# A change to a kernel

A Trainium2 kernel in raw Bass. Each change is traced through the code before it is run; then its result is given, and at the end why.

## The inputs

From the reference program:

~~~python
D_MODEL = 1024
BATCH = 1
SEQ = 1024
DEPTH = 1
N_Q_HEADS = 8
N_KV_HEADS = 2
HEAD_DIM = 64
WINDOW = 128
ATTN_BLOCK = WINDOW
ROPE_THETA = 10000.0
MLSTM_HEADS = 4
MLSTM_HEAD_DIM = 128
MLSTM_CHUNK = 64
CONV_WIDTH = 4
D_FF = -(-8 * D_MODEL // (3 * 256)) * 256
NORM_EPS = 1e-6
ATTN_Q_WIDTH = N_Q_HEADS * HEAD_DIM
ATTN_KV_WIDTH = N_KV_HEADS * HEAD_DIM
MLSTM_WIDTH = MLSTM_HEADS * MLSTM_HEAD_DIM
IN_SPLIT_SIZES = (ATTN_Q_WIDTH, ATTN_KV_WIDTH, ATTN_KV_WIDTH,
                  MLSTM_WIDTH, MLSTM_WIDTH, MLSTM_WIDTH, MLSTM_WIDTH,
                  MLSTM_HEADS, MLSTM_HEADS, D_MODEL, D_MODEL)
IN_WIDTH = sum(IN_SPLIT_SIZES)
RET_HEADS = 8
DSA_HEADS = 8
RET_WIDTH = RET_HEADS * HEAD_DIM
DSA_WIDTH = DSA_HEADS * HEAD_DIM
MIX_WIDTH = RET_WIDTH + DSA_WIDTH
IDX_HEADS = 8
IDX_DIM = 64
TOPK_MAX = 256
RET_CHUNK = 128
Q_BLOCK = 128
D_FF_2 = 2816
CONV_WIDTH_2 = 3
EPS = 1e-6
_drawn_inputs = setup_inputs
def setup_inputs(seed=0):
    out = dict(first_inputs(seed))
    for name, value in second_inputs(seed + 1).items():
        if name != "x":
            out[name + "_2"] = value
    return out
def setup_inputs(seed=0):
    import zlib
    import numpy as np
    out = dict(_drawn_inputs(seed))
    spreads = {}
    factors = {'conv_b': 8.0,
     'attn_sinks': 7.722,
     'mix_norm_post_2': 4.027,
     'ffn_norm_pre_2': 3.753,
     'ffn_norm_post_2': 5.511,
     'conv_b_2': 7.57}
    for name, (base, spread) in spreads.items():
        noise = np.random.default_rng([zlib.crc32(name.encode()), seed]).standard_normal(out[name].shape)
        drawn = base * np.exp(spread * noise) if base else spread * noise
        out[name] = __import__('jax').numpy.asarray(drawn.astype(out[name].dtype))
    for name, factor in factors.items():
        out[name] = (out[name] * factor).astype(out[name].dtype)
    return out
~~~

## The kernel

This version passes the check below. Parts that the changes do not touch are left out, as marked.

~~~python
import itertools
import numpy as np
from contextlib import ExitStack
import concourse.bass as bass
from concourse import mybir
F32 = mybir.dt.float32
R32 = mybir.dt.float32r
I32 = mybir.dt.int32
ALU = mybir.AluOpType
ACT = mybir.ActivationFunctionType
AX = mybir.AxisListType
P = 128
SEQ = 1024
D = 1024
TB = SEQ // P
# ... lines 16 to 19 left out
QH, KVH, HD = 8, 2, 64
MH, MD = 4, 128
# ... lines 22 to 26 left out
RH = 8
# ... lines 28 to 33 left out
        self.eng, self.sem, self.base, self.k, self.i, self.per = eng, sem, 0, 0, None, 0
# ... lines 35 to 45 left out
        at = self.base + self.k
# ... lines 47 to 51 left out
    def sem(self, name):
        self.n += 1
        self.sems.append(self.nc.alloc_semaphore(name=f"{name}_{self.n}"))
        return self.sems[-1]
# ... lines 56 to 59 left out
    def lay(self, kb, name, shape, dt=F32):
        self.n += 1
        return self.nc.alloc_sbuf_tensor_at(f"sb_{name}_{self.n}", shape, dt, offset=self.base + int(kb * 1024))
    def sb(self, scope, name, shape, dt=F32):
        at = self.cursor
# ... lines 65 to 70 left out
    core.cursor = min(core.cursor, at)
# ... lines 72 to 76 left out
class Halves:
# ... lines 78 to 80 left out
    def half(self, k, hf):
# ... lines 82 to 88 left out
def copy(nc, out, x, cst):
    one = cst["ones"][:, 0:1]
    one = one if len(x.shape) == 2 else one.unsqueeze(2)
    return nc.gpsimd.tensor_tensor(out, x, one.to_broadcast(list(x.shape)), ALU.mult)
def in_chunks(eng, round_, chain=None, per=0):
# ... lines 94 to 100 left out
class Opening:
# ... lines 102 to 104 left out
        self.core, self.nc, self.loads, self.rest = core, core.nc, loads, rest
        self.modc, self.cst, self.col, self.hm_gain, self.h, self.ms, self.angles = modc, cst, col, hm_gain, h, ms, angles
        lay = core.lay
# ... lines 108 to 130 left out
        for dst, src in self.loads:
# ... lines 132 to 142 left out
        for dst, src in self.rest:
            sp.dma_start(dst, src).then_inc(self.rest_got, 16)
        sp.wait_ge(self.rest_got, 16 * len(self.rest))
    def tensor(self, pe):
        nc, ps = self.nc, self.core.ps
# ... lines 148 to 154 left out
                    last = nc.tensor.transpose(ps[:, 2 + n % 6, t * P:(t + 1) * P], self.x[hf][:, t, n % KD * P:(n % KD + 1) * P], self.cst["ident"])
                last.then_inc(self.turned, 1)
        def sums(j):
# ... lines 158 to 171 left out
        nc, modc, ps, col = self.nc, self.modc, self.core.ps, self.col
        chain = Chain(dve, self.own)
# ... lines 174 to 207 left out
    def scalar(self, act, split):
# ... lines 209 to 218 left out
        def keep(hf):
            for n in range(hf * KD, hf * KD + KD):
                act.wait_ge(self.turned, n + 1)
                nc.scalar.activation(self.part(n)[0], self.core.ps[:, 2 + n % 6, :], ACT.Copy).then_inc(self.kept, 1)
# ... lines 223 to 233 left out
    def gpsimd(self, pool):
        nc, ms, rs = self.nc, self.ms, self.rs
        pool.wait_ge(self.const_got, 16 * len(self.loads))
        for half in range(2):
            at = slice(4 * half, 4 * half + 4)
            pool.wait_ge(self.squared, 4 * half + 4)
            nc.gpsimd.tensor_scalar(rs[:, at], ms[:, at], EPS, 1.0, ALU.add, ALU.mult).then_inc(self.root, 1)
            pool.wait_ge(self.root, 2 * half + 1)
# ... lines 242 to 248 left out
        for m, n in enumerate(self.POOLED):
            x, part = self.part(n)
            k = n % KD
            pool.wait_ge(self.kept, n + 1)
# ... lines 253 to 259 left out
        self.core, self.wt, self.acc, self.modc, self.cst, self.col = core, wt, acc, modc, cst, col
# ... lines 261 to 297 left out
class Angles:
    def __init__(self, core, scope, cst, pos, cos, sin, zeros):
        self.nc, self.cst, self.pos, self.cos, self.sin, self.zeros = core.nc, cst, pos, cos, sin, zeros
# ... lines 301 to 327 left out
    def sines(self, act):
        act.wait_ge(self.reduced, 1)
        for half in range(2):
            part = slice(half * HD // 2, (half + 1) * HD // 2)
            self.nc.scalar.activation(self.cos[:, :, part], self.rest[:, 0], ACT.Sin).then_inc(self.waves, 1)
            self.nc.scalar.activation(self.sin[:, :, part], self.rest[:, 1], ACT.Sin, scale=(-1.0, 1.0)[half]).then_inc(self.waves, 1)
# ... lines 334 to 514 left out
        self.core, self.nc, self.raw, self.w, self.src, self.h = core, core.nc, raw, w, src, h
# ... lines 516 to 528 left out
class Gates:
    def __init__(self, core, places, if_rows, b_i, b_f, cst, lane, b, gcol, dec, v_ones):
        self.core, self.nc, self.cst, self.if_rows, self.b_i, self.b_f = core, core.nc, cst, if_rows, b_i, b_f
# ... lines 532 to 534 left out
        small = core.lay(places[5], "gate_small", [MH, 3 * TB])
        self.mprev, self.last_less, self.dec_row = (small[:, n * TB:(n + 1) * TB] for n in range(3))
        (self.turned, self.abs_ready, self.exp_out, self.ln_done, self.rows_ready, self.exp_done, self.g_turned) = (core.sem(n) for n in (
# ... lines 538 to 546 left out
    def turn_out(self, pe):
        pe.wait_ge(self.exp_done, 4)
# ... lines 549 to 587 left out
        for q, at in enumerate(LANES):
# ... lines 589 to 597 left out
    def exps(self, act):
        nc, lane = self.nc, self.lane
        act.wait_ge(self.rows_ready, 1)
        nc.scalar.activation(lane[LANES[1]:LANES[1] + MH, :], self.f_row[:, :], ACT.Exp).then_inc(self.exp_done, 1)
        nc.scalar.activation(lane[LANES[2]:LANES[2] + MH, :], self.logf[:, :], ACT.Exp).then_inc(self.exp_done, 1)
        nc.scalar.activation(lane[LANES[3]:LANES[3] + MH, :], self.a_row[:, :], ACT.Exp).then_inc(self.exp_done, 1)
        nc.scalar.activation(self.dec_row, self.dec_row, ACT.Exp).then_inc(self.exp_done, 1)
def window_phase(core, at, h, wv, qT, kT, v, sink, yaT, taps, conv_bias, qkT, soT, gates_of, cst):
    nc, lay = core.nc, core.lay
# ... lines 607 to 612 left out
    pT, ob = lay(at["pT"], "probs_T", [P, 2, 4, P]), lay(at["pT"] + 4, "out_rows", [P, 8, HD])
    masks = lay(at["mask"], "masks", [P, 2, 2 * P])
    small = lay(at["mask"] + 2, "small", [P, 6, 2, 4])
    mx, neg, sd, es, den, part = (small[:, n] for n in range(6))
    gates = gates_of()
    w_got = [core.sem("w_got0"), core.sem("w_got1")]
    (mm_done, base_done, taps_done, silu_done, o_done, hi_done, split_done, s_done, s_read, neg_ready, sunk, exp_done, t_done, t_out_act, t_out_dve,
     pv_done, o_read, ot_done, ya_out, own, passed) = (core.sem(n) for n in (
        "tile_done", "base_done", "taps_done", "silu_done", "o_done", "hi_done", "split_done", "s_done", "s_read", "neg_ready", "sunk", "exp_done",
        "t_done", "t_out_act", "t_out_dve", "pv_done", "o_read", "ot_done", "ya_out", "own", "passed"))
    ps = lambda j: core.ps[:, 2 * j:2 * j + 2, :].rearrange("p b n -> p (b n)")
    column = lambda m: OFF_MQK + m * P if m < n_qk else OFF_MO + (m - n_qk) * P if m < M else OFF_GA
    with nc.Block() as block:
# ... lines 626 to 641 left out
        def _(pe):
# ... lines 643 to 656 left out
            def scores(u):
# ... lines 658 to 665 left out
                last.then_inc(s_done, 1)
            def turn(u):
                pe.wait_ge(exp_done, 5 * u + 5)
# ... lines 669 to 674 left out
                        last = nc.tensor.transpose(core.ps[:, 6 + c, j * P:(j + 1) * P], pr[:, u % 2, j, c * P:(c + 1) * P], cst["ident"])
                last.then_inc(t_done, 1)
            def outputs(u):
                n, g = u // 2, u % 2
                pe.wait_ge(t_out_act, u + 1)
                pe.wait_ge(t_out_dve, u + 1)
# ... lines 681 to 684 left out
                last.then_inc(pv_done, 1)
            def turn_outputs(n):
                pe.wait_ge(o_read, 2 * n + 2)
                for j in range(4):
                    last = nc.tensor.transpose(core.ps[:, 7, j * P:(j + 1) * P], ob[:, 2 * j:2 * j + 2, :], cst["ident"])
                last.then_inc(ot_done, 1)
# ... lines 691 to 714 left out
        def _(dve):
# ... lines 716 to 720 left out
            def maximum(u):
                n, g = u // 2, u % 2
                dve.wait_ge(s_done, u + 1)
                if u >= 2:
                    dve.wait_ge(exp_done, 5 * u - 5)
# ... lines 726 to 731 left out
                nc.vector.tensor_scalar(neg[:, g], mx[:, g], -1.0, None, ALU.mult).then_inc(neg_ready, 1)
                nc.vector.tensor_tensor(sd[:, g], sink[:, g], mx[:, g], ALU.subtract).then_inc(sunk, 1)
            def turned_out(u):
                dve.wait_ge(t_done, u + 1)
                nc.vector.tensor_copy(pT[:, 1], core.ps[:, 7, :]).then_inc(t_out_dve, 1)
                g = u % 2
                dve.wait_ge(exp_done, 5 * u + 5)
                chain(nc.vector.tensor_tensor(den[:, g], den[:, g], es[:, g], ALU.add))
                chain(nc.vector.reciprocal(part[:, g], den[:, g]))
            def scaled(u):
                n, g = u // 2, u % 2
                dve.wait_ge(pv_done, u + 1)
                if n:
                    dve.wait_ge(ot_done, n)
                o = ob[:, 4 * g:4 * g + 4, :].rearrange("p (q a) e -> p a q e", q=2)
                src = core.ps[:, 6, 0:4 * HD].rearrange("p (a q e) -> p a q e", a=2, q=2)
                r = part[:, g].rearrange("p (a q) -> p a q", a=2).unsqueeze(3).to_broadcast([P, 2, 2, HD])
                nc.vector.tensor_tensor(o, src, r, ALU.mult).then_inc(o_read, 1)
# ... lines 750 to 770 left out
        def _(act):
            def exponents(u):
                g = u % 2
                act.wait_ge(neg_ready, u + 1)
                if u >= 2:
                    act.wait_ge(t_done, u - 1)
                    act.wait_ge(o_read, u - 1)
                for j in range(4):
                    nc.scalar.activation(pr[:, g, j], sc[:, g, j], ACT.Exp, bias=neg[:, g, j:j + 1],
                                         accum_out=den[:, g, j:j + 1]).then_inc(exp_done, 1)
                act.wait_ge(sunk, u + 1)
                nc.scalar.activation(es[:, g], sd[:, g], ACT.Exp).then_inc(exp_done, 1)
            def turned_out(u):
                act.wait_ge(t_done, u + 1)
                if u:
                    act.wait_ge(pv_done, u)
                nc.scalar.activation(pT[:, 0], core.ps[:, 6, :], ACT.Copy).then_inc(t_out_act, 1)
            def outputs(n):
                act.wait_ge(ot_done, n + 1)
# ... lines 790 to 826 left out
def recurrent_phase(core, at, h, wv, wba, wbm, qT, kT, v, R, gcol, dec, yaT, soT, w_norm, ya, ym, mT, spill, next_w, cst):
    nc, lay = core.nc, core.lay
# ... lines 829 to 837 left out
    den = lay(at["work"] + 12.125, "den", [P, MH])
    sq, small = lay(at["sq"], "square", [P, MH, MD]), lay(at["sq"] + 2, "head_sums", [P, 2, MH])
# ... lines 840 to 854 left out
    with nc.Block() as block:
# ... lines 856 to 893 left out
        def _(pool):
# ... lines 895 to 907 left out
            def root(n):
                pool.wait_ge(sums, n + 1)
# ... lines 910 to 925 left out
        def _(pe):
# ... lines 927 to 937 left out
            def opening(n):
# ... lines 939 to 950 left out
                last.then_inc(s_done, 1)
# ... lines 952 to 954 left out
                    last = nc.tensor.transpose(core.ps[:, 4, hd * MD:(hd + 1) * MD], kT[:, hd, n * L:(n + 1) * L], cst["ident"])
# ... lines 956 to 982 left out
                    last = nc.tensor.transpose(core.ps[:, 2, hd * MD:(hd + 1) * MD], v[:, n, hd, 0:MD], cst["ident"])
# ... lines 984 to 1013 left out
        def _(dve):
# ... lines 1015 to 1024 left out
            def weighted(n):
                dve.wait_ge(s_done, n + 1)
# ... lines 1027 to 1053 left out
            def centre(n):
                chain(nc.vector.reduce_sum(mean, hrow(n), AX.X))
                chain(nc.vector.tensor_scalar(mean, mean, 1.0 / MD, None, ALU.mult))
                nc.vector.tensor_tensor(hrow(n), hrow(n), mean.unsqueeze(2).to_broadcast([P, MH, MD]), ALU.subtract).then_inc(centred, 1)
            def variance(n):
# ... lines 1059 to 1062 left out
                nc.vector.tensor_scalar(var, var, 1.0 / MD, EPS, ALU.mult, ALU.add).then_inc(sums, 1)
            def normed(n):
                dve.wait_ge(rooted, n + 1)
                dve.wait_ge(centred, n + 1)
                nc.vector.tensor_tensor(hrow(n), hrow(n), var.unsqueeze(2).to_broadcast([P, MH, MD]), ALU.mult).then_inc(rows_ready, 1)
# ... lines 1068 to 1116 left out
        def _(act):
# ... lines 1118 to 1142 left out
            def square(n):
                act.wait_ge(centred, n + 1)
                if n:
                    act.wait_ge(sums, n)
# ... lines 1147 to 1171 left out
class Up:
    CONV, UNITS = 2, 2
    def __init__(self, core, at, h, wg, wu, spill, late, next_w, conv=None):
        self.core, self.nc, self.h, self.sources, self.spill, self.late, self.conv = core, core.nc, h, (wg, wu), spill, late, conv
        base, more_at = at
        lay = core.lay
# ... lines 1178 to 1187 left out
        self.sums = [Pair(lay(base + a, f"h_sum_hi{n}", [P, 4, HALF], R32), lay(base + a + 8, f"h_sum_lo{n}", [P, 4, HALF], R32))
                     for n, a in enumerate((0, 32, 48))]
# ... lines 1190 to 1288 left out
        at = i * 14 + (7 * s + p + 1)
        pool.wait_ge(self.pair_hi, at)
        a, b, op = self.factors(s, p)
        src = a if op is None else self.tmp[:, (5 * s + p) % 2, :].rearrange("p (k c) -> p k c", c=P)
        self.nc.gpsimd.tensor_tensor(self.wp.lo[:, p], src, self.wp.hi[:, p].bitcast(F32), ALU.subtract).then_inc(self.pair_lo, 1)
    def pool(self, pool, closing, following):
# ... lines 1295 to 1302 left out
        nc.gpsimd.tensor_scalar(self.units[:, 0], closing.cst["ident"], 1.0, 0.0, ALU.mult, ALU.add)
        nc.gpsimd.tensor_scalar(self.units[:, 1], closing.cst["ident"], -1.0, 0.0, ALU.mult, ALU.add).then_inc(self.units_made, 1)
# ... lines 1305 to 1337 left out
        nc, core, h = self.nc, self.core, self.h
# ... lines 1339 to 1542 left out
        chain = Chain(dve, self.own)
# ... lines 1544 to 1556 left out
        def old(i, j, before=lambda: None):
# ... lines 1558 to 1651 left out
class Closing:
    BANKS = [0, 1, 2, 3, 4, 5, 6, 7, 0, 1, 2, 3, 6, 7, 1, 3]
    def __init__(self, core, at, tile, kt, wv, gain, mix, x_dram, out_dram, cst, h=None, h_gain=None, h_shift=None, late_banks=(5, 7, 1, 3), first=(), acts=None, before=None):
        self.core, self.nc, self.tile, self.kt, self.wv, self.gain, self.mix = core, core.nc, tile, kt, wv, gain, mix
        self.x_dram, self.out_dram, self.cst, self.h, self.h_gain, self.h_shift = x_dram, out_dram, cst, h, h_gain, h_shift
        lay = core.lay
# ... lines 1658 to 1660 left out
        self.late_banks, self.first, self.acts, self.before = late_banks, first, acts, before
# ... lines 1662 to 1666 left out
        small = lay(at["small"] + 2, "sums", [P, 5 * TB])
# ... lines 1668 to 1720 left out
        src, a, raw, w = self.parts(u)
# ... lines 1722 to 1738 left out
        src, a, raw, w = self.parts(u)
# ... lines 1740 to 1742 left out
        src, a, raw, w = self.parts(u)
# ... lines 1744 to 1786 left out
    def store(self, sp, half):
        for t in range(4 * half, 4 * half + 4):
            sp.wait_ge(self.x_done, t + 1)
            sp.dma_start(self.out_dram[0, t * P:(t + 1) * P, :], self.mix[:, t, :]).then_inc(self.stored[half], 16)
# ... lines 1791 to 1835 left out
    def turn_bank(self, n):
        return 4 + n % 2 if n < KD else self.late_banks[n % len(self.late_banks)]
    def turn(self, pe, n):
        half, ring = (0, 2) if n < KD else (1, len(self.late_banks))
        if n % KD == 0:
            pe.wait_ge(self.y_ready, 4 * half + 4)
# ... lines 1842 to 1873 left out
    def diagonals(self, pool):
        wide = [P, KD, P]
        self.nc.gpsimd.tensor_tensor(self.diag[:, :].rearrange("p (k c) -> p k c", c=P), self.cst["ident"].unsqueeze(1).to_broadcast(wide),
                                     self.gain.unsqueeze(2).to_broadcast(wide), ALU.mult).then_inc(self.diag_ready, 1)
# ... lines 1878 to 1885 left out
                nc.vector.tensor_scalar(self.mix[:, 0, k * P:(k + 1) * P], self.cst["ident"], self.gain[:, k:k + 1], None,
                                        ALU.mult).then_inc(self.diag_ready, 1)
# ... lines 1888 to 1923 left out
    def square(self, act, i):
# ... lines 1925 to 1928 left out
        self.nc.scalar.activation(self.junk[:, 0:HALF], self.core.ps[:, self.BANKS[i], :], ACT.Square, scale=D ** -0.5,
                                  accum_out=self.ssq[:, t, c:c + 1]).then_inc(self.squared, 1)
    def new_square(self, act, t):
        act.wait_ge(self.x_done, t + 1)
        act.wait_ge(self.squared, self.new_square_no(t) - 1)
        self.nc.scalar.activation(self.junk[:, :], self.mix[:, t, :], ACT.Square, scale=D ** -0.5,
                                  accum_out=self.ms[:, t:t + 1]).then_inc(self.squared, 1)
# ... lines 1936 to 1978 left out
    def norm_roots(self, pool, chain, half):
        nc, at = self.nc, slice(4 * half, 4 * half + 4)
        pool.wait_ge(self.squared, self.new_square_no(4 * half + 3))
        chain(nc.gpsimd.tensor_scalar(self.rs2[:, at], self.ms[:, at], EPS, 1.0, ALU.add, ALU.mult))
        nc.gpsimd.tensor_tensor(self.rs2[:, at], self.rs2[:, at], self.cst["minus_half"][:, 0:4], ALU.pow).then_inc(self.rooted, 1)
    def high(self, pool, n):
        pool.wait_ge(self.val_ready, n + 1)
        self.nc.gpsimd.tensor_scalar(self.h.half(n % KD, n // KD).hi, self.value(n), 1.0, 0.0, ALU.mult, ALU.add).then_inc(self.hi_made, 1)
    def pool(self, pool, ahead=None):
        kt = self.kt
        chain = Chain(pool, self.summed)
# ... lines 1990 to 2065 left out
def scores_phase(core, stage, closing, h, wv, base, tables, tables_dram, cos, sin, cst, k_hi, k_lo, av, iw, bias, first_raw, first_w):
    nc, lay = core.nc, core.lay
# ... lines 2068 to 2083 left out
    bank = lambda n: (0, 2, 1)[n % 3]
# ... lines 2085 to 2088 left out
    turn_bank = lambda m: (3, 4, 5)[m % 3] if m < 12 else 3
# ... lines 2090 to 2098 left out
    with nc.Block() as block:
# ... lines 2100 to 2123 left out
        def _(pe):
# ... lines 2125 to 2158 left out
                        last = nc.tensor.transpose(core.ps[:, at, j * P:(j + 1) * P], rs[:, t % 2, j * P:(j + 1) * P], cst["ident"])
# ... lines 2160 to 2162 left out
                        last = nc.tensor.transpose(core.ps[:, at, q * P:(q + 1) * P], q_rows[:, 4 * a + q, :, :].bitcast(F32), cst["ident"])
                last.then_inc(turned, 1)
            def unit(n):
# ... lines 2166 to 2178 left out
                last.then_inc(s_done, 1)
# ... lines 2180 to 2331 left out
        def _(act):
# ... lines 2333 to 2355 left out
            def copies(t):
                n = number[S_, t]
                act.wait_ge(dve_read, n + 1)
                nc.scalar.activation(av[:, t, :], core.ps[:, bank(n), HD:2 * HD], ACT.Copy).then_inc(act_read, 1)
                nc.scalar.activation(iw[:, t, :], core.ps[:, bank(n), 3 * HD:WS], ACT.Copy, scale=TINY).then_inc(act_read, 1)
            def relu(n):
                t, q = units[n]
                act.wait_ge(s_done, n + 1)
# ... lines 2364 to 2439 left out
class TopK:
    def __init__(self, core, scope, bias, tops):
        self.core, self.nc, self.bias, self.tops = core, core.nc, bias, tops
# ... lines 2443 to 2446 left out
        at = core.cursor
# ... lines 2448 to 2471 left out
    def cut_rows(self, act):
        for j in range(NP_):
            act.wait_ge(self.signed, j + 1)
            high = self.rows(j).bitcast(mybir.dt.bfloat16).rearrange("p (n two) -> p n two", two=2)[:, :, 1:2]
            self.nc.scalar.activation(mask_of(self.tops, j).unsqueeze(2), high, ACT.Copy).then_inc(self.cut, 1)
    def compared(self, j, n):
        return mask_of(self.tops, j) if n < TOP_STEPS else self.rows(j)
    def compare(self, dve, chain, n, group):
        nc, at, cols = self.nc, self.value(self.cand), slice(group.start, group.stop)
# ... lines 2481 to 2485 left out
        for j in group:
            if j not in SUMMED:
                chain.note(nc.vector.tensor_scalar(mask_of(self.masks, j), self.compared(j, n), at[:, j:j + 1], 0.0, ALU.is_ge, ALU.add,
                                                   accum_out=self.cnt[:, j:j + 1]))
        if n < BITS - 1:
            chain.note(nc.vector.tensor_scalar(self.later[:, cols], self.cand[:, cols], 1 << (BITS - 2 - n), None, ALU.bitwise_or))
    def count(self, act, n):
        for m, j in enumerate(SUMMED):
# ... lines 2494 to 2496 left out
            self.nc.scalar.activation(mask_of(self.masks, j), mask_of(self.masks, j), ACT.Copy,
                                      accum_out=self.cnt[:, j:j + 1]).then_inc(self.counted, 1)
# ... lines 2499 to 2515 left out
    def sum_above(self, act, j):
        act.wait_ge(self.above, j + 1)
        self.nc.scalar.activation(self.span(self.gt, j), self.span(self.gt, j), ACT.Copy, accum_out=self.cnt[:, j:j + 1]).then_inc(self.summed, 1)
# ... lines 2519 to 2532 left out
class Retention:
    def __init__(self, core, scope, mixT, qT, v_d, k_d, kr, vr, gr, sw, cst):
        self.core, self.nc, self.cst, self.mixT, self.qT = core, core.nc, cst, mixT, qT
# ... lines 2536 to 2555 left out
    def turn_keys(self, pe, r):
        pe.wait_ge(self.kr_got[r % 2], 16 * (r // 2 + 1))
        for j in range(4):
            last = self.nc.tensor.transpose(self.core.ps[:, 3, j * P:(j + 1) * P], self.kr[:, r % 2, j * P:(j + 1) * P], self.cst["ident"])
        return last
    def scores(self, pe, r, turn_out, keys_at):
# ... lines 2562 to 2567 left out
        last.then_inc(self.s_done, 1)
    def outputs(self, pe, r):
        nc, ps, vr = self.nc, self.core.ps, self.heads(self.vr[:, r % 2, :])
# ... lines 2571 to 2586 left out
    def turn_outputs(self, pe, r):
        pe.wait_ge(self.rows_ready, r + 1)
        for j in range(4):
            last = self.nc.tensor.transpose(self.core.ps[:, 3, j * P:(j + 1) * P], self.gr[r % 3][:, j * P:(j + 1) * P], self.cst["ident"])
        return last
    def decays(self, pool, r, turned, keys_at):
# ... lines 2593 to 2595 left out
        nc.gpsimd.tensor_tensor(kr, kr, self.cst["ret_zeta"].unsqueeze(2).to_broadcast([P, RH, HD]), ALU.mult).then_inc(self.kz_done, 1)
# ... lines 2597 to 2600 left out
    def age(self, pool, r):
        pool.wait_ge(self.o_done, r + 1)
        state = self.state[:, :, :, :].rearrange("p j a e -> p j (a e)")
        self.nc.gpsimd.tensor_tensor(state, state, self.cst["ret_chunk"].unsqueeze(2).to_broadcast([P, 4, P]), ALU.mult).then_inc(self.aged, 1)
# ... lines 2605 to 2611 left out
        src = self.core.ps[:, 3, :].rearrange("p (j c) -> p j c", c=P)
        return self.nc.scalar.activation(self.kc[:, :, :], src, ACT.Copy)
    def outputs_out(self, r):
        src = self.core.ps[:, 3, :].rearrange("p (j c) -> p j c", c=P)
# ... lines 2616 to 2624 left out
    def decay(self, dve, r):
        dve.wait_ge(self.s_done, r + 1)
# ... lines 2627 to 2641 left out
    def scaled(self, dve, r):
        gr = self.heads(self.gr[r % 3][:, :])
        dve.wait_ge(self.root, 2 * r + 2)
        dve.wait_ge(self.o_read, r + 1)
        self.nc.vector.tensor_tensor(gr, gr, self.ms[:, r % 2, :].unsqueeze(2).to_broadcast([P, RH, HD]), ALU.mult).then_inc(self.rows_ready, 1)
Q_, K_, V_, G_, A_ = range(5)
STEPS = [max(n - 1, 0) for n in range(4 * TB)] + [BITS] * 11
class Sparse:
    def __init__(self, core, at, small_at, q_tiles, k_parts, av, bias, attT, cst, marked):
# ... lines 2651 to 2669 stand in the diff
            pe.wait_ge(self.s_free, u - 1)
        if u == 4 * RH:
            pe.wait_ge(self.at_out, 3)
        for at in range(0, SPAN[t], HALF):
            to = min(at + HALF, SPAN[t])
            out = self.core.ps[:, self.score_bank(u) + at // HALF, 0:to - at]
            q = self.q_tiles[t][:, u % RH, :]
            nc.tensor.matmul(out, q, self.k_parts.hi[:, at:to], start=True, stop=False)
            last = nc.tensor.matmul(out, q, self.k_parts.lo[:, at:to], start=False, stop=True)
        last.then_inc(self.s_done, 1)
    def turn(self, pe, u):
        t = u // RH
        pe.wait_ge(self.exp_done, u + 1)
        if u:
            pe.wait_ge(self.t_out_act, u if u < 23 or u >= 4 * RH else u - 1)
        if u == 4 * RH:
            pe.wait_ge(self.s_free, u)
        elif u > 4 * RH:
            pe.wait_ge(self.t_out_dve, u - 4 * RH)
# ... lines 2689 to 2717 stand in the diff
        if u % RH == 0 and t >= PICKED[0]:
            dve.wait_ge(self.marked, 2 * (t - PICKED[0] + 1))
        bank = self.score_bank(u)
        src = self.core.ps[:, bank:bank + 2, :].rearrange("p b n -> p (b n)")[:, 0:SPAN[t]] if t >= 4 else self.core.ps[:, bank, 0:SPAN[t]]
        chain(nc.vector.tensor_tensor_reduce(self.sc[:, j, 0:SPAN[t]], src, self.bias[:, AT[t]:AT[t] + SPAN[t]], HD ** -0.5, -3.0e38,
                                             ALU.add, ALU.max, accum_out=self.mx[:, j:j + 1]))
        dve.sem_inc(self.s_free, 1)
        nc.vector.tensor_scalar(self.neg[:, j:j + 1], self.mx[:, j:j + 1], -1.0, None, ALU.mult).then_inc(self.neg_ready, 1)
# ... lines 2726 to 2772 stand in the diff
    items = [(c, t) for c in range(5) for t in range(TB)]
    N = len(items)
    W = 512
    with ExitStack() as scope:
# ... lines 2777 to 2781 left out
        att = sparse_of(top.marked)
        bank = lambda n: n % 3 if n < A_ * TB else n % 2
# ... lines 2784 to 2818 left out
        with nc.Block() as block:
# ... lines 2820 to 2851 left out
            def _(pe):
# ... lines 2853 to 2862 left out
                def turn_rows(n):
                    c, t = items[n]
                    pe.wait_ge(rr_ready, roped[n + 1])
                    for j in range(4):
                        last = nc.tensor.transpose(core.ps[:, 3, j * P:(j + 1) * P], rr[:, rows_no[n] % 2, j * P:(j + 1) * P], cst["ident"])
                    return last
# ... lines 2869 to 2878 left out
                def attending(n, t):
# ... lines 2880 to 2882 left out
                    for k in range(KD):
                        if k == (7 if t == 2 else 5):
                            turn_parts(t - 2)
                        if t == 4 and k == 0:
# ... lines 2887 to 2891 left out
                            att.scores(pe, 0)
                            att.scores(pe, 1)
# ... lines 2894 to 2896 left out
                def unit(u):
# ... lines 2898 to 2904 left out
                    att.head(pe, u)
# ... lines 2906 to 2919 left out
                for n, (c, t) in enumerate(items):
# ... lines 2921 to 2969 left out
                    elif c == Q_ and t == 2:
                        steps(n, 0, 4)
                        turn_rows(0).then_inc(turned, 1)
# ... lines 2973 to 2977 left out
                    if n > 1 and items[n - 1][0] == Q_:
                        turn_free(items[n - 1])
                        turn_rows(n - 1).then_inc(turned, 1)
                for u in range(LATE, TB * RH):
                    unit(u)
                    if u in (16, 20):
# ... lines 2984 to 2993 stand in the diff
                ret.begin(dve, chain)
                top.begin(dve, chain)
                def rope(n):
# ... lines 2997 to 3003 left out
                    co = cos[:, t:t + 1, :].to_broadcast([P, RH, HD])
                    lo = sin[:, t:t + 1, 0:HD // 2].to_broadcast([P, RH, HD // 2])
                    hi = sin[:, t:t + 1, HD // 2:HD].to_broadcast([P, RH, HD // 2])
# ... lines 3007 to 3017 left out
                for n in range(N + 1):
# ... lines 3019 to 3028 left out
                    if n == A_ * TB + 4:
                        att.maximum(dve, chain, 0)
                        att.maximum(dve, chain, 1)
# ... lines 3032 to 3036 left out
                    if 0 <= r < TB:
                        ret.scaled(dve, r)
                    j = n - A_ * TB - 1
                    first, second = EARLY[j + 1] if j + 1 in EARLY else ((), ())
                    for u in first[0:1]:
                        att.rows_of(dve, chain, u)
                    if j in range(NP_):
                        top.add_up(dve, chain, j)
                    for u in first[1:]:
                        att.rows_of(dve, chain, u)
                    if j in range(NP_):
                        top.choose(dve, chain, j)
                    for u in second[0:1]:
                        att.rows_of(dve, chain, u)
                    if j == -1:
                        dve.wait_ge(turned, place[G_, TB - 3] + 1)
                    if j + 1 in range(NP_):
                        top.above_at(dve, chain, j + 1)
                    for u in second[1:]:
# ... lines 3056 to 3062 stand in the diff
                    pool.wait_ge(dve_read, roped[n + 1])
                    a = rr[:, rows_no[n] % 2, :]
                    nc.gpsimd.tensor_tensor(a, a, turned_by[:, :], ALU.add).then_inc(rr_ready, 1)
# ... lines 3066 to 3093 left out
                    if t < TB:
                        pool.wait_ge(q_hi, t + 1)
                        nc.gpsimd.tensor_tensor(q_rows[:, :, 1, :], rr[:, (rows_no[n - 1]) % 2, :].rearrange("p (h e) -> p h e", e=HD),
                                                q_rows[:, :, 0, :].bitcast(F32), ALU.subtract).then_inc(q_lo, 1)
# ... lines 3098 to 3103 stand in the diff
                def highs(c, first, last):
                    for k in range(first, last):
                        n = c * KD + k
                        act.wait_ge(raw_got[n % 4], 16 * (n // 4 + n % 4 // 2))
# ... lines 3108 to 3112 left out
                def rows_out(n):
                    c, t = items[n]
                    turn_done(items[n])
                    nc.scalar.activation(ret.qT[:, t // 4, :, t % 4 * P:(t % 4 + 1) * P], core.ps[:, 3, :].rearrange("p (j q) -> p j q", q=P),
                                         ACT.Copy).then_inc(turn_out, 1)
# ... lines 3118 to 3135 left out
                for n in range(N):
# ... lines 3137 to 3168 left out
                    if 0 < n <= N and items[n - 1][0] == Q_:
                        rows_out(n - 1)
                    first, second = EARLY[n - A_ * TB] if n - A_ * TB in EARLY else ((), ())
                    if n - A_ * TB == 4:
                        att.exponent(act, 0)
                        att.exponent(act, 1)
                    for u in first:
                        att.probs_of(act, u)
                    for u in second[0:1]:
                        att.probs_of(act, u)
# ... lines 3179 to 3185 left out
                    for u in second[1:]:
                        att.probs_of(act, u)
                for u in range(LATE, TB * RH):
                    att.probs_of(act, u)
                    if u == 16:
                        parts_out(TB - 2)
# ... lines 3192 to 3200 stand in the diff
            ("ffn_norm_pre_2", 8), ("ffn_norm_post_2", 8), ("conv_w_2", 132), ("conv_b_2", 44)]
def views(tile, named):
    out, at = {}, 0
    for name, width in named:
# ... lines 3205 to 3207 left out
def block_kernel(nc, dram, out, const_names, ret_names):
# ... lines 3209 to 3212 left out
    H, FREE, X = 7.5, 7.5 + 64, 7.5 + 160
    with ExitStack() as ctx:
        core = Core(nc, dram)
        core.ps = ctx.enter_context(nc.psum_tensor("psum", [P, 8, 512], F32))
        lay = core.lay
# ... lines 3218 to 3228 left out
        cst = {**views(consts, const_names), "ones": ones[:, :]}
# ... lines 3230 to 3237 left out
        early, last = 136, wide_of(const_names) - HD // 2
# ... lines 3239 to 3261 left out
        window_phase(core, dict(raw=FREE + 98, w=w_tiles, y=FREE + 106, sc=FREE + 114, pr=FREE + 122, pT=FREE + 130, mask=FREE + 32.5), h, w_in,
# ... lines 3263 to 3268 left out
        recurrent_phase(core, dict(raw=FREE + 98, w=w_tiles, wb_raw=FREE + 32.5, wb=FREE + 52.5, sg=(FREE + 62, FREE + 134.25), work=FREE + 122, sq=FREE + 52.5),
                        h, w_in, tile_of(dram["w_branch_attn"]), tile_of(dram["w_branch_mlstm"]), qkT[:, 0:4, :], qkT[:, 4:8, :], v_rows, R, gcol, dec,
                        yaT, soT, col("mlstm_norm_w"), lambda k, tok: Pair(yaT_hi[k][:, tok], yaT_lo[:, k, tok]),
                        lambda k, tok: Pair(ymT_hi[:, k, tok], ymT_lo[:, k, tok]), mT,
                        nc.dram_tensor("gates_kept", [2 * KD, P, HALF], F32, kind="Internal").ap(), tile_of(dram["w_out"])[:, 0, :], cst)
# ... lines 3274 to 3277 left out
        closing = Closing(core, dict(raw=H + 32, w=H + 40, gain=H + 56, small=H + 60, a=(FREE + 96, FREE + 104), val=FREE + 4, x=(H, FREE + 64)),
# ... lines 3279 to 3289 left out
        closing = Closing(core, dict(raw=H + 32, w=H + 40, gain=H + 56, small=H + 60, diag=FREE + 12, a=(FREE + 88, FREE + 128), val=FREE + 11, x=(H, None)),
# ... lines 3291 to 3295 left out
        av, iw = lay(FREE + 68.5, "av", [P, TB, HD]), lay(FREE + 70.5, "iw", [P, TB, RH])
# ... lines 3297 to 3310 left out
        attT = lay(FREE + 96, "attended", [P, 4, SEQ])
# ... lines 3312 to 3332 left out
def shape_constants():
# ... lines 3334 to 3336 left out
    small = [("ident", np.eye(128)),
# ... lines 3338 to 3351 left out
    head = 2 * np.arange(4)[None, :] + (p[:, None] >= 64)
# ... lines 3353 to 3380 left out
~~~

## The check

Each version is built for the chip and then run in the instruction-level simulator with its race detector on. The run must end, and the outputs must be finite and agree with the reference within bounds. A version can fail by a data race, a semaphore race, a deadlock, NaN or inf, wrong values, a read of memory that it has not written, or a refusal by the build. The simulator fills memory that was never written with NaN and refuses most reads of bytes that still belong to an earlier tile.

## Change 1, to the kernel above

~~~diff
--- before.py
+++ after.py
@@ -2651,19 +2651,23 @@
         lay = core.lay
         self.core, self.nc, self.q_tiles, self.k_parts, self.av, self.bias, self.attT, self.cst = core, core.nc, q_tiles, k_parts, av, bias, attT, cst
         self.sc, self.pr = lay(at, "scores", [P, 2, SEQ]), lay(at + 8, "probs", [P, 2, SEQ])
-        self.pT, self.ob = lay(at + 16, "probs_T", [P, 2, TB, P]), lay(at + 24, "out_rows", [P, 4, RH, HD])
-        small = lay(small_at, "sparse_small", [P, 4 + 2 * RH])
-        self.mx, self.neg, self.den = small[:, 0:2], small[:, 2:4], small[:, 4:4 + 2 * RH].rearrange("p (a h) -> p a h", h=RH)
+        self.pT = lay(at + 16, "probs_T", [P, 4, TB, P])
+        self.over, self.inverse = lay(at + 36, "inverse_sums", [P, RH, HD]), lay(at + 38, "inverse_turned", [P, 4, P])
+        small = lay(small_at, "sparse_small", [P, 4 + TB * RH])
+        self.mx, self.neg, self.den = small[:, 0:2], small[:, 2:4], small[:, 4:4 + TB * RH].rearrange("p (t h) -> p t h", h=RH)
         self.marked, self.many = marked, TB * RH
-        (self.s_done, self.s_free, self.neg_ready, self.exp_done, self.t_done, self.t_out_act, self.t_out_dve, self.pv_done, self.o_ready, self.ot_done,
-         self.at_out) = (core.sem(n) for n in ("att_scores", "att_free", "neg_ready", "exp_done", "probs_turned", "t_out_act", "t_out_dve", "pv_done",
-                                               "o_ready", "ot_done", "at_out"))
+        (self.s_done, self.s_free, self.neg_ready, self.exp_done, self.t_done, self.t_out_act, self.t_out_dve, self.pv_done, self.o_ready,
+         self.sums_ready, self.wide_ready, self.sums_turned, self.sums_out, self.at_out) = (core.sem(n) for n in (
+            "att_scores", "att_free", "neg_ready", "exp_done", "probs_turned", "t_out_act", "t_out_dve", "pv_done", "o_ready",
+            "sums_ready", "wide_ready", "sums_turned", "sums_out", "at_out"))
     def score_bank(self, u):
         return 4 + u % 2 if u < 4 * RH else 2 * (u % 2)
     def turn_bank(self, u):
         return 4 if u >= 4 * RH else 3 if u > 21 and u % 2 == 0 else 7
-    def out_bank(self, t):
+    def sums_bank(self, t):
         return t % 2 if t < 3 else 7
+    def kept(self, t):
+        return self.pT[:, t, 4:TB, :]
     def scores(self, pe, u):
         nc, t = self.nc, u // RH
         if u >= 2:
@@ -2689,29 +2693,42 @@
         for b in range(t + 1):
             last = self.nc.tensor.transpose(self.core.ps[:, self.turn_bank(u) + b // 4, b % 4 * P:(b % 4 + 1) * P], self.pr[:, u % 2, b * P:(b + 1) * P], self.cst["ident"])
         last.then_inc(self.t_done, 1)
-    def values(self, pe, u):
-        t, head = u // RH, u % RH
-        pe.wait_ge(self.t_out_act, u + 1)
-        if t >= 4:
-            pe.wait_ge(self.t_out_dve, u - 4 * RH + 1)
-        if head == 0 and t:
-            pe.wait_ge(self.o_ready, t)
-        for b in range(t + 1):
-            last = self.nc.tensor.matmul(self.core.ps[:, 6, head * HD:(head + 1) * HD], self.pT[:, u % 2, b, :], self.av[:, b, :], start=b == 0, stop=b == t)
-        last.then_inc(self.pv_done, 1)
+    def values(self, pe, u, half):
+        t, nc = u // RH, self.nc
+        middle = (t + 2) // 2
+        if half == 0:
+            pe.wait_ge(self.t_out_act, u + 2)
+            if t >= 4:
+                pe.wait_ge(self.t_out_dve, u - 4 * RH + 2)
+            if u % RH == 0 and t:
+                pe.wait_ge(self.o_ready, t)
+        for b in range(0, middle) if half == 0 else range(middle, t + 1):
+            for a in range(2):
+                head = u % RH + a
+                last = nc.tensor.matmul(self.core.ps[a * HD:(a + 1) * HD, 6, head // 2 * P:(head // 2 + 1) * P], self.av[:, b, :],
+                                        self.pT[:, (u + a) % 4, b, :], start=b == 0, stop=b == t)
+                if b == t:
+                    last.then_inc(self.pv_done, 1)
     def head(self, pe, u):
         self.turn(pe, u)
-        if u:
-            self.values(pe, u - 1)
+        if u >= 2:
+            self.values(pe, u - 2 - u % 2, u % 2)
         if u + 2 < self.many:
             self.scores(pe, u + 2)
-    def turn_rows(self, pe, t):
-        pe.wait_ge(self.o_ready, t + 1)
+    def turn_sums(self, pe, t):
+        pe.wait_ge(self.wide_ready, t + 1)
+        if t == 2:
+            pe.wait_ge(self.at_out, 1)
+        if t >= 4:
+            pe.wait_ge(self.sums_out, t - 3)
+        for j in range(4):
+            last = self.nc.tensor.transpose(self.core.ps[:, self.sums_bank(t), j * P:(j + 1) * P], self.over[:, 2 * j:2 * j + 2, :], self.cst["ident"])
+        last.then_inc(self.sums_turned, 1)
+    def widen(self, pool, t):
+        pool.wait_ge(self.sums_ready, t + 1)
         if t:
-            pe.wait_ge(self.at_out, t)
-        for j in range(4):
-            last = self.nc.tensor.transpose(self.core.ps[:, self.out_bank(t), j * P:(j + 1) * P], self.ob[:, t % 4, 2 * j:2 * j + 2, :], self.cst["ident"])
-        last.then_inc(self.ot_done, 1)
+            pool.wait_ge(self.sums_turned, t)
+        copy(self.nc, self.over[:, :, :], self.den[:, t, :].unsqueeze(2).to_broadcast([P, RH, HD]), self.cst).then_inc(self.wide_ready, 1)
     def maximum(self, dve, chain, u):
         nc, t, j = self.nc, u // RH, u % 2
         dve.wait_ge(self.s_done, u + 1)
@@ -2726,47 +2743,58 @@
     def turned_low(self, dve, u):
         t = u // RH
         dve.wait_ge(self.t_done, u + 1)
-        self.nc.vector.tensor_copy(self.pT[:, u % 2, 4:t + 1, :], self.core.ps[:, 5, 0:(t - 3) * P].rearrange("p (b q) -> p b q", q=P)).then_inc(self.t_out_dve, 1)
-    def scaled(self, dve, chain, t):
-        nc, sums = self.nc, self.den[:, t % 2]
+        if u < 4 * RH + 3:
+            dve.wait_ge(self.at_out, 3)
+        self.nc.vector.tensor_copy(self.pT[:, u % 4, 4:t + 1, :], self.core.ps[:, 5, 0:(t - 3) * P].rearrange("p (b q) -> p b q", q=P)).then_inc(self.t_out_dve, 1)
+    def inverted(self, dve, t):
         dve.wait_ge(self.exp_done, (t + 1) * RH)
-        chain(nc.vector.reciprocal(sums, sums))
+        self.nc.vector.reciprocal(self.den[:, t, :], self.den[:, t, :]).then_inc(self.sums_ready, 1)
+    def taken(self, dve, t):
+        src = self.core.ps[:, 6, :].rearrange("p (j q) -> p j q", q=P)
         dve.wait_ge(self.pv_done, (t + 1) * RH)
-        if t >= 4:
-            dve.wait_ge(self.ot_done, t - 3)
-        nc.vector.tensor_tensor(self.ob[:, t % 4, :, :], self.core.ps[:, 6, :].rearrange("p (h e) -> p h e", e=HD),
-                                sums.unsqueeze(2).to_broadcast([P, RH, HD]), ALU.mult).then_inc(self.o_ready, 1)
+        if t < 3:
+            self.nc.vector.tensor_copy(self.kept(t), src).then_inc(self.o_ready, 1)
+        else:
+            dve.wait_ge(self.sums_out, t - 2)
+            self.nc.vector.tensor_tensor(self.attT[:, :, t * P:(t + 1) * P], src, self.inverse[:, :, :], ALU.mult).then_inc(self.o_ready, 1)
+    def scaled(self, dve, t):
+        dve.wait_ge(self.sums_turned, t + 1)
+        dve.wait_ge(self.o_ready, t + 1)
+        src = self.core.ps[:, self.sums_bank(t), :].rearrange("p (j q) -> p j q", q=P)
+        self.nc.vector.tensor_tensor(self.attT[:, :, t * P:(t + 1) * P], self.kept(t), src, ALU.mult).then_inc(self.at_out, 1)
     def rows_of(self, dve, chain, u):
         if u >= 4 * RH:
             self.turned_low(dve, u)
-        if u and u % RH == 0:
-            self.scaled(dve, chain, u // RH - 1)
+        if u % RH == RH - 1:
+            self.inverted(dve, u // RH)
+        if u > RH and u % RH == 1:
+            self.taken(dve, u // RH - 1)
         if u + 2 < self.many:
             self.maximum(dve, chain, u + 2)
     def exponent(self, act, u):
         t, j = u // RH, u % 2
-        if u % RH == 0 and t >= 2:
-            act.wait_ge(self.o_ready, t - 1)
         act.wait_ge(self.neg_ready, u + 1)
         self.nc.scalar.activation(self.pr[:, j, 0:SPAN[t]], self.sc[:, j, 0:SPAN[t]], ACT.Exp, bias=self.neg[:, j:j + 1],
-                                  accum_out=self.den[:, t % 2, u % RH:u % RH + 1]).then_inc(self.exp_done, 1)
+                                  accum_out=self.den[:, t, u % RH:u % RH + 1]).then_inc(self.exp_done, 1)
     def turned_high(self, act, u):
         t = u // RH
         act.wait_ge(self.t_done, u + 1)
         k = min(t + 1, 4)
-        self.nc.scalar.activation(self.pT[:, u % 2, 0:k, :], self.core.ps[:, self.turn_bank(u), 0:k * P].rearrange("p (b q) -> p b q", q=P),
+        self.nc.scalar.activation(self.pT[:, u % 4, 0:k, :], self.core.ps[:, self.turn_bank(u), 0:k * P].rearrange("p (b q) -> p b q", q=P),
                                   ACT.Copy).then_inc(self.t_out_act, 1)
     def probs_of(self, act, u):
         self.turned_high(act, u)
         if u + 2 < self.many:
             self.exponent(act, u + 2)
-    def rows_out(self, act, t):
-        act.wait_ge(self.ot_done, t + 1)
-        self.nc.scalar.activation(self.attT[:, :, t * P:(t + 1) * P], self.core.ps[:, self.out_bank(t), :].rearrange("p (j q) -> p j q", q=P),
-                                  ACT.Copy).then_inc(self.at_out, 1)
+    def turned_sums(self, act, t):
+        act.wait_ge(self.sums_turned, t + 1)
+        if t > 3:
+            act.wait_ge(self.o_ready, t)
+        self.nc.scalar.activation(self.inverse[:, :, :], self.core.ps[:, self.sums_bank(t), :].rearrange("p (j q) -> p j q", q=P),
+                                  ACT.Copy).then_inc(self.sums_out, 1)
 EARLY = {4: ((), (0, 1)), 5: ((2, 3), (4, 5)), 6: ((6, 7), (8, 9)), 7: ((10, 11), (12, 13))}
 LATE = 14
-ROWS_AFTER = {23: 0, 25: 1, 27: 2, 33: 3, 41: 4, 49: 5, 57: 6}
+SUMS_AFTER = {23: 0, 25: 1, 27: 2, 32: 3, 40: 4, 48: 5, 56: 6}
 def spread_phase(core, h, wv, cos, sin, cst, bias, retention_of, spill, q_rows, q_tiles, tops, sparse_of, first_w, next_w, next_raw, next_first):
     nc = core.nc
     starts = [OFF_RET, OFF_RET + 512, OFF_RET + 1024, OFF_RET + 1536, OFF_AQ]
@@ -2984,10 +3012,11 @@
                         turn_parts(TB - 2 + (u == 20))
                     if u == 23:
                         pe.wait_ge(dve_read, roped[N])
-                    if u in ROWS_AFTER:
-                        att.turn_rows(pe, ROWS_AFTER[u])
-                att.values(pe, TB * RH - 1)
-                att.turn_rows(pe, TB - 1)
+                    if u in SUMS_AFTER:
+                        att.turn_sums(pe, SUMS_AFTER[u])
+                for half in range(2):
+                    att.values(pe, TB * RH - 2, half)
+                att.turn_sums(pe, TB - 1)
             @block.vector
             def _(dve):
                 chain = Chain(dve, own)
@@ -3056,7 +3085,9 @@
                         att.rows_of(dve, chain, u)
                 for u in range(LATE, TB * RH):
                     att.rows_of(dve, chain, u)
-                att.scaled(dve, chain, TB - 1)
+                    if SUMS_AFTER.get(u, 3) < 3:
+                        att.scaled(dve, SUMS_AFTER[u])
+                att.taken(dve, TB - 1)
             @block.gpsimd
             def _(pool):
                 def add_turned(n):
@@ -3098,6 +3129,8 @@
                 pool.wait_ge(top.marked, 2 * NP_)
                 pool.wait_ge(next_got, 16)
                 split_tile(nc, pool, passed, next_hi, 1, next_raw, next_first, next_done)
+                for t in range(TB):
+                    att.widen(pool, t)
                 pool.wait_ge(next_done, 1)
             @block.scalar
             def _(act):
@@ -3192,9 +3225,9 @@
                         parts_high(TB - 1)
                     if u == 20:
                         parts_out(TB - 1)
-                    if u in ROWS_AFTER:
-                        att.rows_out(act, ROWS_AFTER[u])
-                att.rows_out(act, TB - 1)
+                    if SUMS_AFTER.get(u, 0) > 2:
+                        att.turned_sums(act, SUMS_AFTER[u])
+                att.turned_sums(act, TB - 1)
 def small_layouts():
     return [("c", 8), ("b_ada", 48), ("g_pre_mix", 8), ("g_post_mix", 8), ("g_pre_ffn", 8), ("g_post_ffn", 8),
             ("mlstm_norm_w", 4), ("conv_w", 32), ("conv_b", 8), ("mix_norm_pre_2", 8), ("mix_norm_post_2", 8),
~~~

### Trace

1. The diff, hunk by hunk.
 - Init: `pT` grows from two slots to four (16 KiB, at+16 to at+32, taking the old `ob`). `over` (at+36) and `inverse` (at+38) are new, 2 KiB each. `den` is now per tile, `small` 68 words. There are new semaphores; `ot_done` goes.
 - `out_bank` becomes `sums_bank`; `kept(t)` is blocks 4..7 of slot t.
 - `values` produces transposed outputs for a pair of heads in two halves, bank 6. `head` calls it with a lag of two units.
 - `turn_rows` becomes `turn_sums`, and `widen` is new on GpSimd.
 - DVE: `turned_low` slot u%4, `inverted`, `taken`, `scaled`; `rows_of` reordered.
 - ACT: `exponent` loses its `o_ready` wait, `turned_high` uses slot u%4, `turned_sums` replaces `rows_out`.
 - `SUMS_AFTER` and its call sites on PE, DVE and ACT, and the `widen` loop on GpSimd.

2. Layout. `pT` is 4·8·128·4 = 16384 bytes, ending at at+32. `over` is 8·64·4 = 2048 bytes and `inverse` 4·128·4 = 2048 bytes, disjoint. What sits around at+36 and after `small` is in lines left out, so no finding.

3. Operands of `values`. lhsT `av[:, b, :]` is [128, 64], rhs `pT[:, (u+a)%4, b, :]` is [128, 128], and out is 64 partitions from 0 or 64 by 128 columns. That is av.T times turned probabilities, and the start partitions are legal column tiles. The a=0 and a=1 groups are open together in bank 6. Does one `start` erase the other's partial sum? The Trainium skill's PSUM page states that the zero region is bank × written quadrants, and groups in different quadrants are independent: quadrants 0-1 against 2-3. Heads 0 and 2 share quadrants, but pair 0 ends before pair 2 starts, and only bits are cleared, not data.

4. Counts of `values`. t=0: middle 1, half 0 does b=0 and increments twice; half 1 is empty. t=1: b=0, then b=1. t=7: b=0..3, then 4..7. `pv_done` is 8 per tile. `head(2)` calls values(0,0), `head(3)` values(0,1), `head(63)` values(60,1), and the tail runs values(62, both). All 32 pairs run.

5. Slot reuse of `pT`. `turned_high(p+4)` writes slot p%4 after `t_done` ≥ p+5, which comes from turn(p+4) in head(p+4). The last read, values(p,1), is in head(p+3), earlier on PE, and MATMULs complete in program order. Ordered. `kept(0..2)` is overwritten by `turned_low(32..34)`, guarded by `dve.wait_ge(self.at_out, 3)`; scaled(0..2) ran at u=23, 25, 27. Ordered.

6. Sums chain. inverted(0) at u=7 raises `sums_ready`; widen(0) reads `den` afterwards. widen(t) waits `sums_turned` ≥ t before rewriting `over`. `copy` gets a 3-D x, unsqueezes the ones, and writes SBUF only, legal on GpSimd. turn_sums(0) and (1) use banks 0 and 1 after `dve_read` at u=23; t=2 uses bank 0 after `at_out` ≥ 1; t=3 uses bank 7 after turn(32) waited `t_out_act` ≥ 32, covering u=31 in bank 7. t=4 waits `sums_out` ≥ 1. `inverse` is rewritten at t=4 after `o_ready` ≥ 4, which is taken(3). taken(3..7) wait `sums_out` 1..5, and exactly five turned_sums run.

7. Deadlock over these? taken(3) at DVE u=33 needs `pv_done` 32 from values(30,1) in head(33), and `sums_out` 1 from ACT after unit 32; neither needs rows_of(33). values(32,0) in head(34) needs `o_ready` 4, from rows_of(33). scores(32) in head(30) needs `at_out` 3, from DVE u=27. widen sits behind `next_got`, whose DMA conditions are left out. No cycle shows.

8. Waits that left with the old `values`. The old head(u) ran turn(u), then values(u−1), which waited `t_out_act` ≥ u, and only then scores(u+2). The new one waits `t_out_act` ≥ u+2 of its own pair, only in half 0. Which later PSUM writes leaned on the old wait?
 - Turns: `u if u < 23 or u >= 4 * RH else u - 1`. For u=23, bank 7, last used by u=21, needs 22: it waits 22. For u=24, bank 3, last used by 22, needs 23: it waits 23. For u=32 it waits 32. These close.
 - Scores below 32 use banks 4 and 5, which turns below 32 do not use. These close.
 - Scores from 32 on use `2 * (u % 2)`: scores(32) takes banks 0 and 1; scores(33) takes banks 2 and 3. Bank 3 is a turn bank for even u from 22 to 30. This one needs tracing.

9. scores(33) is issued in head(31). turn(30) wrote bank 3 (`3 if u > 21 and u % 2 == 0`), and turned_high(30) on ACT reads it: `self.core.ps[:, self.turn_bank(u), 0:k * P]` with k=4, the whole bank, incrementing `t_out_act` to 31. So scores(33) needs `t_out_act` ≥ 31. Its second column block goes to `self.score_bank(u) + at // HALF` = 2+1 = 3, since tiles from t=4 read two banks.
 PE waits after turn(30):
 - head(30), values(28,0): `t_out_act` ≥ 30.
 - scores(32): `s_free` ≥ 31 and `at_out` ≥ 3.
 - turn(31): `exp_done` ≥ 32 and `t_out_act` ≥ 30.
 - values(28,1): half 1, no wait.
 - scores(33): `s_free` ≥ 32; the `u == 4 * RH` wait is for 32 only.
 The old values(30) in head(31) waited `t_out_act` ≥ 31 exactly here; the new code does not.

10. Is 31 implied another way? `exp_done` 32 is exponent(31), in probs_of(29), which precedes turned_high(30) on ACT. `s_free` 32 is maximum(31), in DVE rows_of(29), which also needs nothing from turned_high(30). `at_out` 3 comes from u=27. So nothing orders the ACT read of bank 3 before the matmul write. Issue order on PE covers only turn(30) itself. Lines at the top of `unit` are left out; nothing printed supplies the wait.

11. The companion cases: scores(35) and later reuse banks 2 and 3 under `s_free`, and turns have moved to banks 4 and 5, so only scores(33) is exposed. turn(32) on banks 4 and 5 has `s_free` ≥ 32. The Trainium skill's PSUM page says that a TensorE write and a ScalarE access to one bank × quadrant at the same time are a collision, and its rule is to semaphore-guard PSUM by bank × quadrant.

12. Weighing. The arithmetic, counts, slots and `inverse` handshake hold. The fault is the unordered pair in bank 3: turned_high(30) reading, scores(33) writing. The missing ordering is there on every schedule, so a race detector should report it even where ACT happens to be ahead. Unseen placements at at+36 and the position of `next_got` are lesser risks. The forecast is a data race on PSUM bank 3.

Verdict before the run: it fails with a data race (chance of passing: 8 in 100).

### Result

The version failed with a data race.

~~~text
PsumBankConflict: PSUM bank conflict (core 0): PE WRITE(psum) and the earlier Activation READ(psum) both use PSUM bank 3, partitions 0-31, and nothing orders them: the earlier instruction is Activation instruction #1285 and engine PE is only synchronized with Activation instructions through #1284.
Prior Instruction I-18897 : ACT Activation wait:S[probs_turned_546]>=31 out=[dt.float32@sb_probs_T_538_13563_set+2048:[[4096, 128], [1, 512]]] in=[dt.float32@psum_set+1536:[[4096, 128], [1, 512]], 0, 1, 0] func=ActivationFunctionType.Copy  update:S[t_out_act_547]++1
Current Instruction I-15630 :  PE Matmult out=[dt.float32@psum_set+1536:[[4096, 128], [1, 128]]] in=[dt.float32r@sb_ak_hi_408_6732_set+512:[[1024, 128], [1, 128]], dt.float32r@sb_q_tile4_482_13532_set+128:[[1024, 128], [1, 128]]] start_tensor_calc=True stop_tensor_calc=False tile_size=(128, 128) tile_position=(0, 0) 
~~~

## Trying a fix

Step 9 already found this. The message's PE write into bank 3 (`psum_set+1536`, `sb_q_tile4` at +128) is scores(33). The Activation read waiting `probs_turned` >= 31 is turned_high(30), #1285, while PE has synchronized only through #1284. The repair needs `t_out_act` >= 31 before scores(33); only that unit is exposed.

~~~diff
--- before.py
+++ after.py
@@ -2675,4 +2675,6 @@
         if u == 4 * RH:
             pe.wait_ge(self.at_out, 3)
+        if u == 4 * RH + 1:
+            pe.wait_ge(self.t_out_act, u - 2)
         for at in range(0, SPAN[t], HALF):
             to = min(at + HALF, SPAN[t])
~~~

For u = 33 the new wait asks for 31, the count that turned_high(30) raises after its read of bank 3. That copy needs only turn(30), issued in head(30), and nothing from scores(33), so no cycle arises. Turn banks and the later score units keep their own waits. The remaining risk is a second fault past this point, in the tiles from t = 4 or in the unseen surroundings of `over` and `inverse`; a pass is likely. Chance of passing: 84 in 100.

The patched version passed the check.

The run confirms that the added wait closes the reported pair and that no second fault shows in the simulator; the patched version was not run on a chip. It cures the fault, and every part of the change stays. The wait stands before the loop, so it also holds back the matmuls of `scores(33)` into bank 2, which `turned_high(30)` does not touch; for bank 3 the overlap that it removes is the fault itself. "That copy needs only turn(30)" is too narrow: on ACT it also follows `exponent(31)`, which waits `neg_ready` ≥ 32; that rests on `scores(31)`, so no cycle arises.

## Why change 1 failed

The rule is from the Trainium skill's PSUM page: two engines on one bank × quadrant need an order. The page says the hardware does not arbitrate, so an overlap on a chip raises `PSUM_COLLISION` and can corrupt the read. Before the change, `head(31)` ran `values(30)` ahead of `scores(33)`, and its wait protected the bank. Whether this pair overlaps in time on a chip was not tested.

The trace in hindsight. Steps 8 to 10 decided it, and they hold. Step 10 leaned on left-out lines at the top of `unit`; the message confirms that nothing there supplies the wait. Steps 2 and 7 left open the placement at at+36 and the conditions before `widen`; the patched version, unchanged there, passed the check, which settles both for the simulator.

To carry over. When a change moves or batches a consumer, list every later instruction on that engine, read or write, that relied on the consumer's semaphore wait, above all where a PSUM bank passes from one use to another, as bank 3 does here from turned probabilities to scores.
